# A change to a kernel

A Trainium2 kernel in raw Bass. Each change is traced through the code before it is run; then its result is given, and at the end why.

## The inputs

From the reference program:

~~~python
D_MODEL = 1024
BATCH = 1
SEQ = 256
DEPTH = 2
N_BRANCH = 4
MIX_W = D_MODEL // N_BRANCH
HEAD_DIM = 64
CONV_A_K = 31
NA_HEADS = MIX_W // HEAD_DIM
NA_ROWS = 8
NA_COLS = 16
GRID_W = 64
DIL_HEADS = MIX_W // HEAD_DIM
DIL_PAIRS = ((128, 1), (512, 4), (2048, 16))
SWA_Q_HEADS = MIX_W // HEAD_DIM
SWA_KV_HEADS = SWA_Q_HEADS // 2
SWA_WINDOW = 128
Q_BLOCK = 128
ROPE_THETA = 500000.0
ROPE_DIMS = HEAD_DIM // 4
D_FF = 2816
FFN_CONV_K = 3
EPS = 1e-6
NEG_INF = -1e30
IN_SIZES = (
    N_BRANCH * D_MODEL,
    2 * MIX_W,
    3 * NA_HEADS * HEAD_DIM,
    3 * DIL_HEADS * HEAD_DIM,
    SWA_Q_HEADS * HEAD_DIM,
    2 * SWA_KV_HEADS * HEAD_DIM,
)
N_IN = sum(IN_SIZES)
IN_SPLITS = [int(s) for s in np.cumsum(IN_SIZES)[:-1]]
DEPTH_2 = 1
CHUNK = 128
SSD_INNER = D_MODEL
SSD_HEADDIM = 64
SSD_HEADS = SSD_INNER // SSD_HEADDIM
SSD_GROUPS = 2
SSD_STATE = 128
SSD_CONV = 4
SSD_CONV_DIM = SSD_INNER + 2 * SSD_GROUPS * SSD_STATE
LRU_WIDTH = D_MODEL
LRU_BLOCKS = 4
def setup_inputs(seed=0):
    out = dict(first_inputs(seed))
    for name, value in second_inputs(seed + 1).items():
        if name != "x":
            out[name + "_2"] = value
    return out
def setup_inputs(seed=0):
    import zlib
    import numpy as np
    out = dict(_drawn_inputs(seed))
    spreads = {}
    factors = {'g_mix': 3.23,
     'gate_b': 8.0,
     'a_conv_b': 4.246,
     'a_ln_g': 3.628,
     'a_ln_b': 8.0,
     'na_qn': 8.0,
     'na_kn': 8.0,
     'na_rpb': 3.077,
     'dil_qn': 8.0,
     'dil_kn': 8.0,
     'swa_qn': 8.0,
     'swa_kn': 8.0,
     'swa_sink': 8.0,
     'ffn_conv_b': 4.457,
     'norm_mix_2': 3.556,
     'ssd_conv_b_2': 5.661,
     'ssd_norm_2': 29.068,
     'lru_conv_b_2': 8.386,
     'lru_b_a_2': 35.22,
     'lru_b_i_2': 50.322,
     'norm_ffn_2': 14.743,
     'ffn_conv_b_2': 21.062,
     'norm_final_2': 23.243,
     'ssd_d_2': 64.0}
    for name, (base, spread) in spreads.items():
        noise = np.random.default_rng([zlib.crc32(name.encode()), seed]).standard_normal(out[name].shape)
        drawn = base * np.exp(spread * noise) if base else spread * noise
        out[name] = __import__('jax').numpy.asarray(drawn.astype(out[name].dtype))
    for name, factor in factors.items():
        out[name] = (out[name] * factor).astype(out[name].dtype)
    return out
~~~

## The kernel

This version passes the check below. Parts that the changes do not touch are left out, as marked.

~~~python
from contextlib import ExitStack, contextmanager
import numpy as np
import concourse.bass as bass
from concourse import mybir
F32 = mybir.dt.float32
F32R = mybir.dt.float32r
ALU = mybir.AluOpType
ACT = mybir.ActivationFunctionType
AX = mybir.AxisListType.X
P = 128
T = 256
D = 1024
CH = D // P
DEPTH = 2
EPS = 1e-6
NEG = -1e30
RING = 4
HD = 64
ROPE = 16
NG1 = 4
QKT = 11
VT = 5
TAPS = 31
# ... lines 24 to 26 left out
GROUP_KEYS = ((2, 1), (1, 2), (0, 2))
# ... lines 28 to 36 stand in the diff
PAD1 = -UNITS1 % RING
# ... lines 38 to 46 stand in the diff
    (8, 10, 512, 64, 6), (9, 10, 512, 64, 7)]
def columns(widths):
    at, out = 0, {}
    for name, w in widths:
# ... lines 51 to 57 stand in the diff
RET_H = 4
# ... lines 59 to 76 left out
        self.n, self.loops, self.n_loops, self.last = {}, [], 0, None
    def value(self, sem, role, back=0):
        v = self.n.get((sem.name, role), 0) - back
        for reg, loop in self.loops:
            per = self.per_trip.get((loop, sem.name, role), 0)
            if per:
                v = reg * per + v
        return v
    def skip(self, sem, k=1, role="wait"):
        self.n[(sem.name, role)] = self.n.get((sem.name, role), 0) + k * STEP.get(sem.name, 1)
    def next(self, sem, k=1, role="wait"):
        self.skip(sem, k, role)
        return self.value(sem, role)
    def inc(self, sem, k=1):
        self.skip(sem, k, "made")
        self.last = sem
        return k * STEP.get(sem.name, 1)
    def made(self, sem, back=0):
        return self.value(sem, "made", back)
# ... lines 96 to 99 left out
        before = dict(self.n)
# ... lines 101 to 108 left out
def program(nc, t, per_trip, found, blocks=3):
    with ExitStack() as ctx:
        def sb(name, n, dt=F32):
            return ctx.enter_context(nc.sbuf_tensor(name, [P, n], dt))
        def signal(name, step=1):
            sem = ctx.enter_context(nc.semaphore(name))
            STEP[sem.name] = step
            return sem
        raw = [sb(f"raw{s}", D) for s in range(RING)]
        w_hi = [sb(f"w_hi{s}", D, F32R) for s in range(RING)]
        w_lo = [sb(f"w_lo{s}", D, F32R) for s in range(RING)]
        both = sb("both", 2 * CH * T, F32R)
        h_hi, h_lo = (both, 0), (both, 1)
        y_hi, y_lo = sb("y_hi", 2 * CH * T, F32R), sb("y_lo", 2 * CH * T, F32R)
# ... lines 123 to 125 left out
        common = sb("common", NK0)
# ... lines 127 to 138 left out
        prm = sb("prm", max(NP1, NP2))
        psum = ctx.enter_context(nc.psum_tensor("psum", [P, 8 * 512], F32))
        def a1(name, lo, n):
            return arena[:, A1[name] + lo:A1[name] + lo + n]
        def a2(name, lo, n, parts=P, table=A2):
            lo = lo + table[name]
            return arena[0:parts, lo:lo + n] if isinstance(lo, int) else arena[0:parts, bass.ds(lo, n)]
        def ar(name, lo, n, parts=P):
            return a2(name, lo, n, parts, A2R)
        def c2(name, lo, n, parts=P):
            return a2("consts", K2[name] + lo, n, parts)
        def p2(name, lo=0, n=1, parts=P):
            lo = lo + P2[name]
            return prm[0:parts, lo:lo + n] if isinstance(lo, int) else prm[0:parts, bass.ds(lo, n)]
        def seg(h):
# ... lines 154 to 159 stand in the diff
            heads = 2 * GROUP_TILES[g]
            return a1("gates", 16 * T, 1024).rearrange("p (r h d) -> p r h d", r=2, d=HD)[:, :, 0:heads]
# ... lines 162 to 165 left out
        def gain_rows(at, n=1):
# ... lines 167 to 169 left out
        def bank(b, lo=0, n=512):
            return psum[:, b * 512 + lo:b * 512 + lo + n]
        def tok(buf, half, lo=0, n=D):
            return buf[:, half * D + lo:half * D + lo + n]
        def slot(s):
            return bank(4 + s, 0, T)
        def turned_chunk(c, lo=0, n=T):
# ... lines 177 to 183 left out
        def raw_chunk(c, slots, lo=0, n=T):
# ... lines 185 to 187 left out
        def merged_turned(pair, c, lo=0, n=T):
            return bank(4 + pair[c % 2], c // 2 % 2 * T + lo, n)
        result = arena[:, 2 * CH * T:3 * CH * T]
        ident, ones, ones256 = (common[:, K0[n]:K0[n] + P] for n in ("ident", "ones", "ones256"))
        def part_of(buf, c, lo, n):
            whole, part = buf
            return whole[:, (2 * c + part) * T + lo:(2 * c + part) * T + lo + n]
        def chunk(buf, c, n=1):
            if isinstance(buf, tuple):
                return part_of(buf, c, 0, T)
            return buf[:, c * T:(c + n) * T] if isinstance(c, int) else buf[:, bass.ds(c * T, n * T)]
        raw_full = [signal(f"raw_full{s}", 16) for s in range(RING)]
        hi_ready, lo_ready = signal("hi_ready"), signal("lo_ready")
        unit_done = signal("unit_done")
        slot_free = signal("slot_free")
        act_free = signal("act_free")
# ... lines 204 to 210 stand in the diff
        acc_done = signal("acc_done")
# ... lines 212 to 223 left out
        yhi_ready, ylo_ready = signal("yhi_ready"), signal("ylo_ready")
        mixf_ready = signal("mixf_ready")
        fhi_ready, flo_ready = signal("fhi_ready"), signal("flo_ready")
# ... lines 227 to 245 left out
        branch_out, mt_ready, mhi_ready, mlo_ready = (signal(n) for n in ("branch_out", "mt_ready", "mhi_ready", "mlo_ready"))
        merged_ready, result_dve, result_act = signal("merged_ready"), signal("result_dve"), signal("result_act")
# ... lines 248 to 251 left out
        def _(sp):
# ... lines 253 to 259 left out
            def load_group(at, u, s):
# ... lines 261 to 267 left out
                unit = t["units"][at + first:at + first + step * (n - 1) + 1:step, :, lo:lo + D // n].rearrange("u p c -> p u c")
                sp.dma_start(raw[s][:, :].rearrange("p (u c) -> p u c", u=n), unit).then_inc(raw_full[s], d.inc(raw_full[s]))
            def load(index, s):
                sp.wait_ge(hi_ready, d.next(hi_ready))
                sp.wait_ge(lo_ready, d.next(lo_ready))
                unit = t["units"][index] if isinstance(index, int) else t["units"][bass.ds(index, 1)].rearrange("a p c -> p (a c)")
                sp.dma_start(raw[s][:, :], unit).then_inc(raw_full[s], d.inc(raw_full[s]))
            for s in range(RING):
                load_group(0, RING + s, s)
            sp.dma_start(ck("cos", 0, NK1 - K1["cos"]), t["consts1"][:, K1["cos"]:]).then_inc(consts1_full, d.inc(consts1_full))
            for layer in range(DEPTH):
# ... lines 279 to 293 stand in the diff
                    load(u + layer * PAD1, u % RING)
# ... lines 295 to 337 left out
        def _(act):
            d = Desk(act, "act", per_trip, found)
            units_hi = [0]
            def high(n=1):
                for _ in range(n):
                    if not d.loops and d.n.get((hi_ready.name, "made"), 0) >= total_units:
                        return
                    s = units_hi[0] % RING
                    units_hi[0] += 1
                    act.wait_ge(raw_full[s], d.next(raw_full[s]))
                    act.wait_ge(unit_done, d.next(unit_done, 1, "slot"))
                    act.activation(w_hi[s][:, :], raw[s][:, :], ACT.Copy).then_inc(hi_ready, d.inc(hi_ready))
# ... lines 350 to 426 left out
            def turned_scores(h):
                act.wait_ge(pt_ready, d.next(pt_ready))
                act.activation(a1("pts", h * 512, 512), bank(2), ACT.Copy).then_inc(pts_ready, d.inc(pts_ready))
            def y_high(p):
                act.wait_ge(o_ready, d.next(o_ready))
                act.activation(chunk(y_hi, PIECES[p][4]), bank(3, T, T), ACT.Copy).then_inc(yhi_ready, d.inc(yhi_ready))
            d.skip(unit_done, RING)
            act.dma_start(prm[:, :], t["params1"][0]).then_inc(params_full, d.inc(params_full))
            act.wait_ge(init, d.next(init))
            for layer in range(DEPTH):
                def load_params1():
                    if layer == 0:
                        high()
# ... lines 440 to 450 stand in the diff
                    high()
                    act.wait_ge(unit_done, d.next(unit_done))
                    act.activation(a1("sg", k * T, T), slot(2 + k), ACT.Sigmoid).then_inc(sg_ready, d.inc(sg_ready))
                act.activation(small[:, 57:58], small[:, 60:61], ACT.Sqrt)
                def spread_gains():
                    act.wait_ge(gain_out, d.next(gain_out))
                    if layer == 0:
                        act.wait_ge(consts1_full, 16)
                        act.wait_ge(gain_out, d.next(gain_out))
                        act.activation(ck("hstat", 0, 4 * ROPE), bank(2, 6 * HD, 4 * ROPE), ACT.Copy).then_inc(act_own, d.inc(act_own))
# ... lines 461 to 484 left out
                def turned_tiles(b, j, n):
                    act.wait_ge(qt_ready, d.next(qt_ready))
                    act.activation(a1("qk", j * T, n * T), bank(b, 0, n * T), ACT.Copy).then_inc(qk_ready, d.inc(qk_ready))
                high(4)
                spread_gains()
                for g in range(3):
# ... lines 491 to 493 left out
                    if g:
                        at = GROUP_AT[g - 1]
                        turned_tiles(0, at, 2)
# ... lines 497 to 524 stand in the diff
                        act.activation(a1("sg", 0, 2 * T), a1("conv", 0, 2 * T), ACT.Square).then_inc(sq_ready, d.inc(sq_ready))
                    if p == LN_AT + 2:
                        act.wait_ge(var_ready, d.next(var_ready))
                        act.activation(rows[:, :], bank(3, 0, T), ACT.Copy).then_inc(var_out, d.inc(var_out))
# ... lines 529 to 541 stand in the diff
                    else:
                        for k in range(2):
                            act.wait_ge(hf_ready, d.next(hf_ready))
                            act.activation(a1("sg", k * T, T), a1("conv", k * T, T), ACT.Silu,
                                           bias=prm[:, P1["ln_b"] + k:P1["ln_b"] + k + 1]).then_inc(act_own, d.inc(act_own))
# ... lines 547 to 585 stand in the diff
                    copy_low(k)
                def middle(j, b, k):
                    act.wait_ge(sum_ready, d.next(sum_ready))
                    cols = P1["ffn"] + 4 * k
                    at = (lambda o: prm[:, bass.ds(j * 8 + (cols + o), 1)])
                    act.activation(pre[:, (2 * b + k) * T:(2 * b + k + 1) * T], slot(2 * b + k), ACT.Identity,
                                   scale=at(1), bias=at(3)).then_inc(pre_ready, d.inc(pre_ready))
# ... lines 593 to 640 left out
            def next_slot():
                slots[0] += 1
                return (slots[0] - 1) % RING
# ... lines 644 to 893 left out
        def _(pe):
            d = Desk(pe, "pe", per_trip, found)
            n_units, n_slots = [0], [0]
            def next_slot():
                s = n_slots[0] % RING
                n_slots[0] += 1
                return s
            def mm3(out, hi, lo, r_hi, r_lo, start, stop, **kw):
                pe.matmul(out, hi, r_hi, start=start, stop=False, **kw)
                pe.matmul(out, lo, r_hi, start=False, stop=False, **kw)
                return pe.matmul(out, hi, r_lo, start=False, stop=stop, **kw)
            def blocks_of(w, k):
                return w[:, k * P:(k + 1) * P]
            def unit():
                s = n_units[0] % RING
                n_units[0] += 1
                pe.wait_ge(lo_ready, d.next(lo_ready))
                return s
            def linear_unit(src_hi, src_lo, first=None, free=slot_free):
                s = unit()
                o = slot(next_slot())
                if free is not None:
                    pe.wait_ge(free, d.next(free))
                for c in range(CH):
                    if first is not None:
                        pe.wait_ge(first, d.next(first))
                    last = mm3(o, blocks_of(w_hi[s], c), blocks_of(w_lo[s], c), chunk(src_hi, c), chunk(src_lo, c),
                               c == 0, c == CH - 1)
                last.then_inc(unit_done, d.inc(unit_done))
# ... lines 923 to 994 left out
                        at = A1["qk"] + TILE_AT[q_tile] * T + r * P
                        ak = A1["qk"] + TILE_AT[k_tile] * T
# ... lines 997 to 1019 left out
            def last_two_turning(hi, lo, c, ready):
                pair = []
                spare[:] = [(n_slots[0] + 2) % RING, (n_slots[0] + 3) % RING]
                def piece(half, g, k):
                    at, cols = (c + k) * T + half * P, slice(g * 512, (g + 1) * 512)
                    return mm3(bank(2 * half + g), hi[:, at:at + P], lo[:, at:at + P], w_hi[pair[k]][:, cols], w_lo[pair[k]][:, cols],
                               False, k == 1, skip_group_check=True)
                for half, g in ((0, 0), (0, 1), (1, 0)):
                    for k in range(2):
                        if half == g == 0:
                            pair.append(unit())
                            pe.wait_ge(ready, d.next(ready))
                        last = piece(half, g, k)
                    last.then_inc(acc_done, d.inc(acc_done))
                pe.wait_ge(slot_free, d.value(slot_free, "wait", -RING))
                pe.wait_ge(x_ready, d.next(x_ready, 2))
                turn_raw(0, range(CH))
                piece(1, 1, 0).then_inc(unit_done, d.inc(unit_done))
                pe.wait_ge(x_ready, d.next(x_ready))
                turn_raw(1, range(4)).then_inc(turned, d.inc(turned))
                piece(1, 1, 1).then_inc(unit_done, d.inc(unit_done))
# ... lines 1041 to 1084 left out
            for layer in range(DEPTH):
# ... lines 1086 to 1089 left out
                def group_unit(g, part):
                    s = unit()
                    if part == 0:
                        free = slot_free if g < 2 else act_free
                        pe.wait_ge(free, d.next(free, 2))
                        next_slot(), next_slot()
                    for half in range(2):
                        for c in range(2):
                            at = 2 * part + c, half * P, P
# ... lines 1099 to 1103 left out
                def turn_tiles(g, tiles, b):
                    for k, j in enumerate(tiles):
# ... lines 1106 to 1113 stand in the diff
                last.then_inc(gain_out, d.inc(gain_out))
# ... lines 1115 to 1130 left out
                pe.wait_ge(act_free, d.value(act_free, "wait", -1))
# ... lines 1132 to 1135 left out
                for p in range(len(PIECES)):
                    more = p + 1 < len(PIECES)
                    fill()
                    if p == 0:
# ... lines 1140 to 1145 stand in the diff
                        scores(p + 1)
                    fill()
                    if p:
                        pe.wait_ge(yhi_ready, d.next(yhi_ready))
                        pe.wait_ge(ylo_ready, d.next(ylo_ready))
# ... lines 1151 to 1155 left out
                        pe.wait_ge(var_out, d.next(var_out))
# ... lines 1157 to 1164 stand in the diff
                    if p == LN_AT:
                        for k in range(2):
                            last = pe.matmul(bank(3, 0, T), ones256, a1("conv", k * T, T), start=(k == 0), stop=(k == 1))
                        last.then_inc(mean_ready, d.inc(mean_ready))
                    if p == LN_AT + 1:
                        pe.wait_ge(sq_ready, d.next(sq_ready))
                        for k in range(2):
# ... lines 1172 to 1208 stand in the diff
                feed_forward(FF1 - 2)
                last_two(f_hi, f_lo, 0, flo_ready)
            turn_norm()
            linear_unit(h_hi, h_lo, hlo_ready)
            for _ in range(3):
                linear_unit(h_hi, h_lo)
# ... lines 1215 to 1432 left out
        def _(dve):
# ... lines 1434 to 1522 left out
                        dve.tensor_scalar(bank(3, k * T, T), u, prm[:, w:w + 1], prm[:, P1["conv_b"] + k:P1["conv_b"] + k + 1], ALU.mult, ALU.add)\
# ... lines 1524 to 1561 left out
                dve.tensor_tensor(a1("sc", (2 * (p % 2) + h) * 512, 512).rearrange("p (r k) -> p r k", r=2), bank(h).rearrange("p (r k) -> p r k", r=2),
                                  small[:, c + 4:c + 6].to_broadcast([P, 2, T]), ALU.mult).then_inc(sc_ready, d.inc(sc_ready))
# ... lines 1564 to 1583 left out
            for layer in range(DEPTH):
                norm(P1["g_mix"], new_params=True)
                for k in range(2):
                    dve.wait_ge(sg_ready, d.next(sg_ready))
                    lo = k * (T + TAPS - 1) + TAPS // 2
# ... lines 1589 to 1595 stand in the diff
                        i = next(taps, None)
# ... lines 1597 to 1605 left out
                def rope(g):
# ... lines 1607 to 1622 left out
                    for half in range(2):
                        dve.wait_ge(vec, d.made(vec, 1))
                        dve.tensor_tensor(whole[half], whole[half], other[half], ALU.add).then_inc(vec, d.inc(vec))
                def keys(g):
                    first, n_keys = GROUP_KEYS[g][0], 2 * GROUP_KEYS[g][1]
                    dve.wait_ge(vec, d.made(vec))
                    for half in range(2):
                        part = group_bank(g, half)[:, first * P:first * P + n_keys * HD].rearrange("p (h d) -> p h d", d=HD)
# ... lines 1631 to 1636 stand in the diff
                dve.wait_ge(gain_ready, d.next(gain_ready))
# ... lines 1638 to 1651 left out
                for p in range(len(PIECES)):
                    if p + 1 < len(PIECES):
                        softmax_scores(p + 1)
                    else:
                        dve.wait_ge(sd_ready, d.next(sd_ready))
                        dve.reciprocal(rstd[:, :], rows[:, :]).then_inc(vec, d.inc(vec))
                        dve.wait_ge(d.last, d.made(d.last))
# ... lines 1659 to 1664 stand in the diff
                        dve.wait_ge(yhi_ready, d.next(yhi_ready))
                        dve.tensor_tensor(chunk(y_lo, 0, 2), a1("sg", 0, 2 * T), chunk(y_hi, 0, 2).bitcast(F32), ALU.subtract)\
                            .then_inc(ylo_ready, d.inc(ylo_ready))
# ... lines 1668 to 1670 left out
                    if p == LN_AT:
                        dve.wait_ge(mean_ready, d.next(mean_ready))
# ... lines 1673 to 1705 stand in the diff
                    buf = [pre[:, (2 * b + k) * T:(2 * b + k + 1) * T] for k in range(2)]
                    up = 2 * b + 1
                    here = bank(3, 0, T) if first else low_part(up)[0]
# ... lines 1709 to 1712 left out
                    def last_tap(k, dst, done):
                        dve.scalar_tensor_tensor(dst[:, 0:T - 1], slot(2 * b + k)[:, 1:T], at(k, 2), buf[k][:, 0:T - 1], ALU.mult, ALU.add)\
                            .then_inc(done, d.inc(done))
# ... lines 1716 to 1754 left out
            def next_slot():
                slots[0] += 1
                return (slots[0] - 1) % RING
# ... lines 1758 to 1850 left out
                dve.tensor_copy(a2("qk", b * T, T), slot(s)).then_inc(slot_free, d.inc(slot_free))
# ... lines 1852 to 1859 left out
                dve.tensor_copy(a2("qk", (RING + q) * T, T), slot(s)).then_inc(slot_free, d.inc(slot_free))
# ... lines 1861 to 1943 left out
                dve.tensor_tensor(a2("qk", c * T, T), a2("qk", c * T, T), c2("cos", 0, T), ALU.mult)\
# ... lines 1945 to 1948 left out
                dve.tensor_tensor(a2("qk", c * T, T), a2("qk", c * T, T), tmp, ALU.add)\
# ... lines 1950 to 2052 left out
    common = np.zeros((P, NK0), np.float32)
# ... lines 2054 to 2056 left out
    k1 = np.zeros((P, NK1), np.float32)
    part = np.arange(P)
# ... lines 2059 to 2081 left out
def cols(w, order):
    w = w[:, order]
    return w.reshape(CH, P, -1, P).transpose(2, 1, 0, 3).reshape(-1, P, D)
# ... lines 2085 to 2090 stand in the diff
    return v.reshape(-1, P).T
def interleave(*parts):
    return np.stack(parts, 1).reshape(-1, *parts[0].shape[1:])
def lag2(pairs, acc):
    out = []
    for j in range(len(pairs)):
        out += list(pairs[j])
        if j >= 2:
            out.append(acc[j - 2])
    return out + [acc[-2], acc[-1]]
def block1_layout(a):
    units, params, bias = [], [], []
# ... lines 2103 to 2108 left out
    swa_heads = np.concatenate([np.arange(64) + 64 * h for h in (0, 2, 1, 3)])
# ... lines 2110 to 2125 stand in the diff
        units.append(np.zeros((PAD1, P, D), np.float32))
        p = np.zeros((P, NP1), np.float32)
        def put(name, m):
# ... lines 2129 to 2135 stand in the diff
        put("ln_g", per_part(a["a_ln_g"][l]))
        put("ln_b", per_part(a["a_ln_b"][l]))
        gains = ["na_qn"] * 2 + ["na_kn"] * 2 + ["dil_qn"] * 2 + ["dil_kn"] * 2 + ["swa_qn"] * 2 + ["swa_kn"]
        put("qk_g", np.stack([np.tile(a[g][l], 2) for g in gains], 1))
# ... lines 2140 to 2148 left out
def constants2():
    k = np.zeros((P, NK2), np.float32)
    part, q = np.arange(P), np.arange(T)
    k[part ^ 1, K2["perm"] + part] = 1.0
    inv = np.float32(1.0) / (np.float32(10000.0) ** np.linspace(0.0, 1.0, 64, dtype=np.float32))
    ang = q.astype(np.float32)[None, :] * inv[part // 2][:, None]
    k[:, K2["cos"]:K2["cos"] + T] = np.cos(ang)
    k[:, K2["sin"]:K2["sin"] + T] = np.sin(ang) * np.where(part % 2, 1, -1)[:, None]
    back = np.concatenate([q[None, :] - part[:, None], (q[None, P:] - part[:, None] - P)], 1)
    k[:, K2["causal"]:K2["causal"] + W15] = back >= 0
    for h in range(RET_H):
        log_gamma = np.log(1.0 - 2.0 ** (-5.0 - h))
        k[:, K2["decay"] + h * W15:K2["decay"] + (h + 1) * W15] = np.where(back >= 0, np.exp(np.maximum(back, 0) * log_gamma), 0) * P ** -0.5
        k[:, K2["hot"] + h * RET_H + h] = 1.0 / (2 * P)
    for h in range(HEADS):
        k[h, K2["sel"] + h * P:K2["sel"] + (h + 1) * P] = 1.0
    return k
# ... lines 2166 to 2168 left out
    z, xbc, dt, ly, lx, qk, v, g, gates = (cols(w, np.arange(lo, hi)) for lo, hi in (
        (o[0], o[1]), (o[1], o[2]), (o[2], o[2] + P), (o[3], o[4]), (o[4], o[5]), (o[5], o[7]), (o[7], o[8]), (o[8], o[9]), (o[9], o[10])))
# ... lines 2171 to 2173 left out
    wb = [cols(m, np.arange(D)) for m in a["w_branch_2"][0]]
    gb = [interleave(gates[n * CH:(n + 1) * CH], wb[n]) for n in range(3)]
    wo = rows_of(a["w_o_2"][0])
# ... lines 2177 to 2179 left out
    units = [lx, dt, xbc, interleave(lru, qk[:4]), qk[4:], ly, gb[1], v, z, g, gb[0], gb[2], wo, ff]
    p = np.zeros((P, NP2), np.float32)
    def put(name, m):
        p[:m.shape[0], P2[name]:P2[name] + m.shape[1]] = m
# ... lines 2184 to 2199 left out
def kernel(**inputs):
# ... lines 2201 to 2203 left out
    units, params1, bias1 = block1_layout(a)
    units2, params2 = block2_layout(a)
# ... lines 2206 to 2212 stand in the diff
             for n, v in arrays.items()}
        t["out"] = nc.dram_tensor("out", (D, T), F32, kind="ExternalOutput").ap()
# ... lines 2215 to 2221 left out
~~~

## The check

Each version is built for the chip and then run in the instruction-level simulator with its race detector on. The run must end, and the outputs must be finite and agree with the reference within bounds. A version can fail by a data race, a semaphore race, a deadlock, NaN or inf, wrong values, a read of memory that it has not written, or a refusal by the build. The simulator fills memory that was never written with NaN and refuses most reads of bytes that still belong to an earlier tile.

## Change 1, to the kernel above

~~~diff
--- before.py
+++ after.py
@@ -28,9 +28,7 @@
 GROUP_ROPE = ((1, 2), (3, 1), (0, 4))
 GROUP_AT = (0, 3, 7)
 TILE_AT = {0: 0, 5: 1, 10: 2, 1: 3, 2: 4, 3: 5, 4: 6, 6: 7, 7: 8, 8: 9, 9: 10}
-LAG = 3
 LN_AT = 2
-LATE_GATES = 2
 SCALE = 0.125
 UNITS1 = 4 + QKT + VT + 4 * CH + 2 * CH + 3 * FF1
 UNITS_BEFORE = 4 + QKT + VT
@@ -38,9 +36,8 @@
 REAL = DEPTH * UNITS1
 SWA_TILE = 8
 SPARE1, SPARE2 = (2, 3), (3, 0)
-BRANCH_AT = (0, 1, 2, 4, 6, 8, 10, 12)
-OUT_AT = (3, 5, 7, 9, 11, 13, 14, 15)
-BRANCH_ORDER = [*BRANCH_AT[:LAG + 1]] + [k for c in range(CH - LAG - 1) for k in (OUT_AT[c], BRANCH_AT[c + LAG + 1])] + [*OUT_AT[CH - LAG - 1:]]
+MIX_ORDER = [(n, g) for g in range(2) for n in (1, 2, 0, 3)]
+GATES_SUMMED = ((0,), (1,), (2, 3), (4,), (5,), (6, 7))
 PIECES = [
     (0, 2, 0, 64, 2), (1, 3, 128, 64, 3),
     (4, 6, 256, 64, 4), (5, 7, 384, 64, 5),
@@ -51,7 +48,7 @@
         out[name] = at
         at += w
     return out, at
-P1, NP1 = columns([("g_mix", CH), ("g_ffn", CH), ("gate_b", 4 * CH), ("conv_w", 2 * TAPS), ("conv_b", 2),
+P1, NP1 = columns([("g_mix", CH), ("g_ffn", CH), ("conv_w", 2 * TAPS), ("conv_b", 2),
                    ("ln_g", 2), ("ln_b", 2), ("qk_g", QKT), ("sink", 4), ("ffn", 8 * FF1)])
 SSD_T = 12
 HEADS, GROUPS = 16, 2
@@ -154,6 +151,13 @@
             return a2("seg", h % 4 * W15, W15) if h % 4 < 3 else pre[:, 0:W15]
         def ck(name, lo, n, parts=P):
             return arena[0:parts, A1["consts"] + K1[name] + lo:A1["consts"] + K1[name] + lo + n]
+        def gate_home(k, half):
+            n, g = MIX_ORDER[k]
+            return a1("gates", half * 4 * D + n * D + g * 512, 512)
+        def mixed_tokens(half, lo, n):
+            return a1("qk", half * D + lo, n)
+        def mixed_turned(g, pair, k, lo=0, n=T):
+            return bank(4 + pair[k // 2] if g else 2 + k // 2, k % 2 * T + lo, n)
         def group_bank(g, half):
             return bank(4 + 2 * (g % 2) + half)
         def group_squares(g):
@@ -204,7 +208,8 @@
         x_in = [signal(f"x_in{q}", 16) for q in range(4)]
         loaded, consts1_full = signal("loaded", 16), signal("consts1_full", 16)
         params_full = signal("params_full", 16)
-        bias_full = signal("bias_full", 16)
+        bias_full, gate_b_full = signal("bias_full", 16), signal("gate_b_full", 16)
+        gate_sum, tanh_ready = signal("gate_sum"), signal("tanh_ready")
         init = signal("init")
         vec, act_own = signal("vec"), signal("act_own")
         gate_done = signal("gate_done")
@@ -279,15 +284,13 @@
                 at = layer * (UNITS1 + PAD1)
                 mixed = UNITS_BEFORE + 4 * CH
                 done = 0 if layer else 2 * RING
-                branches = [mixed + k for k in BRANCH_ORDER]
-                order = list(range(mixed - 2)) + branches[:2] + [mixed - 2, branches[2], mixed - 1] + branches[3:]
-                for u in range(done, len(order)):
+                for u in range(done, mixed + 2 * CH):
                     s = (layer * UNITS1 + u) % RING
                     if RING <= u < UNITS_BEFORE:
                         load_group(at, u, s)
                     else:
-                        load(at + order[u], s)
-                first, end = layer * UNITS1 + len(order), (layer + 1) * UNITS1
+                        load(at + u, s)
+                first, end = layer * UNITS1 + mixed + 2 * CH, (layer + 1) * UNITS1
                 ahead = -first % RING
                 groups = (end - first - ahead) // RING
                 for u in range(first, first + ahead):
@@ -440,11 +443,11 @@
                     else:
                         act.dma_start(prm[:, :], t["params1"][layer]).then_inc(params_full, d.inc(params_full))
                 norm(load_params1, P1["g_mix"], 2, True, 0 if layer else 1)
-                act.activation(prm[:, P1["gate_b"]:P1["gate_b"] + 4 * CH], prm[:, P1["gate_b"]:P1["gate_b"] + 4 * CH], ACT.Copy, scale=0.5)\
-                    .then_inc(act_own, d.inc(act_own))
-                act.wait_ge(d.last, d.made(d.last))
                 act.dma_start(a1("bias", 0, 4 * 2 * T), t["bias1"][layer])\
                     .then_inc(bias_full, d.inc(bias_full))
+                def load_gate_bias(n):
+                    act.dma_start(a1("gates", n * D, D), t["gate_b1"][layer:layer + 1, n * D:(n + 1) * D].broadcast_to([P, D]))\
+                        .then_inc(gate_b_full, d.inc(gate_b_full))
                 high()
                 d.skip(unit_done, 2)
                 for k in range(2):
@@ -497,28 +500,27 @@
                         turned_tiles(1, at + 2, GROUP_TILES[g - 1] - 2)
                     high()
                     queries(g)
+                    load_gate_bias(g)
                     high()
                 act.activation(small[:, 62:63], small[:, 60:61], ACT.Exp)
                 act.wait_ge(unit_done, d.next(unit_done, 4))
                 for half in range(2):
                     last = act.activation(a1("v", half * VT * P, 4 * P), group_bank(3, half), ACT.Copy)
                 last.then_inc(act_free, d.inc(act_free, 2))
+                load_gate_bias(3)
                 high()
                 exps(0, 0)
                 turned_tiles(2, GROUP_AT[2], 2)
-                gate_tiles = [0]
-                def gate():
-                    g = gate_tiles[0]
-                    gate_tiles[0] += 1
-                    late = g - 4 * CH + LATE_GATES
-                    act.wait_ge(unit_done, d.next(unit_done))
-                    act.activation(a1("gates", g * T, T), slot((UNITS_BEFORE + g) % RING) if late < 0 else bank(late, 0, T), ACT.Tanh, scale=0.5,
-                                   bias=prm[:, P1["gate_b"] + g:P1["gate_b"] + g + 1]).then_inc(act_free, d.inc(act_free))
-                gate()
+                def gates(k):
+                    for half in (1, 0):
+                        act.wait_ge(gate_sum, d.next(gate_sum))
+                        last = act.activation(gate_home(k, half), gate_home(k, half), ACT.Tanh, scale=0.5)
+                    last.then_inc(tanh_ready, d.inc(tanh_ready))
                 exps(0, 1)
                 turned_tiles(2, GROUP_AT[2] + 2, 2)
                 for p in range(len(PIECES)):
                     more = p + 1 < len(PIECES)
+                    summed_before = GATES_SUMMED[p - 1] if p else ()
                     high()
                     if p == LN_AT + 1:
                         act.wait_ge(hf_ready, d.next(hf_ready))
@@ -529,13 +531,14 @@
                     if not more:
                         act.activation(rows[:, :], rows[:, :], ACT.Sqrt, bias=small[:, 60:61]).then_inc(sd_ready, d.inc(sd_ready))
                         act.activation(small[:, 61:62], small[:, 60:61], ACT.Silu)
-                    gate()
+                    for k in summed_before[:1]:
+                        gates(k)
                     high()
                     turned_scores(0)
-                    gate()
-                    high()
+                    high(1 if more else 2)
                     turned_scores(1)
-                    gate()
+                    for k in summed_before[1:]:
+                        gates(k)
                     high()
                     if more:
                         exps(p + 1, 0)
@@ -547,39 +550,29 @@
                         act.wait_ge(d.last, d.made(d.last))
                         act.activation(chunk(y_hi, 0, 2), a1("sg", 0, 2 * T), ACT.Copy).then_inc(yhi_ready, d.inc(yhi_ready))
                     y_high(p)
-                    gate()
                     high()
                     if more:
                         exps(p + 1, 1)
-                        gate()
                 def feed_high(b, *homes):
                     n = T // len(homes)
                     for k, home in enumerate(homes):
                         act.wait_ge(mixf_ready, d.next(mixf_ready))
                         act.activation(f_hi[:, b * T + k * n:b * T + (k + 1) * n], home[:, k * n:(k + 1) * n], ACT.Copy)\
                             .then_inc(fhi_ready, d.inc(fhi_ready))
-                def mixed_high(c):
-                    act.wait_ge(mixf_ready, d.next(mixf_ready))
-                    act.activation(chunk(y_hi, CH + c), bank(7 - 2 * (c % 2), 0, T), ACT.Copy, scale=0.5)\
-                        .then_inc(fhi_ready, d.inc(fhi_ready))
-                mixed_high(0)
+                def mixed_highs(g, pair):
+                    act.wait_ge(mt_ready, d.next(mt_ready))
+                    for k in range(4):
+                        act.activation(chunk(y_hi, CH + 4 * g + k), mixed_turned(g, pair, k), ACT.Copy, scale=0.5)\
+                            .then_inc(fhi_ready, d.inc(fhi_ready))
+                gates(6)
                 high()
-                d.skip(unit_done, 2)
-                gate()
-                high()
-                mixed_high(1)
-                high()
-                mixed_high(2)
-                d.skip(unit_done)
-                gate()
-                high(2)
-                mixed_high(3)
-                high()
-                for c in range(4, CH):
-                    high(2)
-                    mixed_high(c)
-                high(2)
-                d.skip(unit_done, 2 * CH - 3)
+                gates(7)
+                high(4)
+                mixed_highs(0, None)
+                high(7)
+                mixed_highs(1, (0, 1))
+                high(3)
+                d.skip(unit_done, 4 * CH + 2 * CH)
                 late_norm(P1["g_ffn"], SPARE1, (0, 1))
                 def taken_low(k):
                     act.wait_ge(unit_done, d.next(unit_done))
@@ -1106,8 +1099,22 @@
                         for half in range(2):
                             last = pe.transpose(bank(b, k * T + half * P, P), group_tokens(g, half, j * P, P), ident)
                     last.then_inc(qt_ready, d.inc(qt_ready))
+                parts = iter(range(4 * len(MIX_ORDER)))
+                pair = []
                 def fill():
-                    linear_unit(h_hi, h_lo, free=act_free)
+                    k, part = divmod(next(parts), 4)
+                    s = unit()
+                    if part == 0:
+                        free = act_free if k < 2 else slot_free
+                        pe.wait_ge(free, d.next(free, 2))
+                        pair[:] = [next_slot(), next_slot()]
+                    for half in range(2):
+                        for c in range(2):
+                            at = 2 * part + c, half * P, P
+                            last = mm3(bank(4 + pair[half]), part_of(h_hi, *at), part_of(h_lo, *at),
+                                       w_hi[s][:, c * 512:(c + 1) * 512], w_lo[s][:, c * 512:(c + 1) * 512],
+                                       part == 0 and c == 0, part == 3 and c == 1)
+                    last.then_inc(unit_done, d.inc(unit_done))
                 for k in range(6):
                     last = pe.matmul(bank(2, k * HD, HD), prm[:, P1["qk_g"] + 2 * k:P1["qk_g"] + 2 * k + 1].to_broadcast([P, P]), ident[:, 0:HD],
                                      start=True, stop=True)
@@ -1140,6 +1147,8 @@
                         pe.wait_ge(qk_ready, d.next(qk_ready))
                     turn_scores(p, 0)
                     fill()
+                    if not more:
+                        fill()
                     pe.wait_ge(pts_ready, d.next(pts_ready))
                     turn_scores(p, 1)
                     if more:
@@ -1157,8 +1166,7 @@
                     pe.wait_ge(pts_ready, d.next(pts_ready))
                     attend(p)
                     fill()
-                    if more:
-                        fill()
+                    fill()
                     if p in (LN_AT, LN_AT + 1):
                         pe.wait_ge(yhi_ready, d.value(yhi_ready, "wait", -1))
                         pe.wait_ge(ylo_ready, d.value(ylo_ready, "wait", -1))
@@ -1172,37 +1180,43 @@
                             last = pe.matmul(bank(3, 0, T), ones256, a1("sg", k * T, T), start=(k == 0), stop=(k == 1))
                         last.then_inc(var_ready, d.inc(var_ready))
                 d.skip(hf_ready, 2)
-                pe.wait_ge(yhi_ready, d.next(yhi_ready, 2))
-                pe.wait_ge(ylo_ready, d.next(ylo_ready, 2))
-                def branch_unit(free):
+                def branch_unit(n):
                     s = unit()
-                    pe.wait_ge(free, d.next(free, 2))
-                    pair = [next_slot(), next_slot()]
-                    for n in range(NG1):
-                        o = bank(4 + pair[n // 2], n % 2 * T, T)
-                        for c in (2 * n, 2 * n + 1):
-                            last = mm3(o, blocks_of(w_hi[s], c), blocks_of(w_lo[s], c), chunk(y_hi, c), chunk(y_lo, c),
-                                       c == 2 * n, c == 2 * n + 1)
+                    pe.wait_ge(slot_free, d.next(slot_free, 2))
+                    pair = next_slot(), next_slot()
+                    for half in range(2):
+                        for c in range(2):
+                            at = (2 * n + c) * T + half * P
+                            last = mm3(bank(4 + pair[half]), y_hi[:, at:at + P], y_lo[:, at:at + P],
+                                       w_hi[s][:, c * 512:(c + 1) * 512], w_lo[s][:, c * 512:(c + 1) * 512], c == 0, c == 1)
                     last.then_inc(unit_done, d.inc(unit_done))
                 def out_unit(c):
                     s = unit()
-                    pe.wait_ge(flo_ready, d.next(flo_ready))
+                    pe.wait_ge(flo_ready, d.next(flo_ready, 4) if c == 0 else d.value(flo_ready, "wait") if c < 4 else d.next(flo_ready))
                     token_rows(s, y_hi, y_lo, CH + c, 0, first=(c == 0))
                     token_rows(s, y_hi, y_lo, CH + c, 1, first=(c == 0)).then_inc(unit_done, d.inc(unit_done))
-                def late_gate(b):
-                    s = unit()
-                    for c in range(CH):
-                        last = mm3(bank(b, 0, T), blocks_of(w_hi[s], c), blocks_of(w_lo[s], c), chunk(h_hi, c), chunk(h_lo, c), c == 0, c == CH - 1)
-                    last.then_inc(unit_done, d.inc(unit_done))
-                for c in range(LAG + 1):
-                    branch_unit(act_free if c < 2 else slot_free)
-                    if c in (1, 2):
-                        late_gate(c - 1)
-                pe.wait_ge(act_free, d.next(act_free, LATE_GATES))
-                for c in range(LAG + 1, CH):
-                    out_unit(c - LAG - 1)
-                    branch_unit(slot_free)
-                for c in range(CH - LAG - 1, CH - 2):
+                def turn_mixed(g):
+                    pe.wait_ge(merged_ready, d.next(merged_ready))
+                    pair = None
+                    if g:
+                        pe.wait_ge(slot_free, d.next(slot_free, 2))
+                        pair = next_slot(), next_slot()
+                    for k in range(4):
+                        for half in range(2):
+                            last = pe.transpose(mixed_turned(g, pair, k, half * P, P), mixed_tokens(half, g * 512 + k * P, P), ident)
+                    last.then_inc(mt_ready, d.inc(mt_ready))
+                for k in range(4):
+                    if MIX_ORDER[k][0] in (0, 3):
+                        pe.wait_ge(yhi_ready, d.next(yhi_ready))
+                        pe.wait_ge(ylo_ready, d.next(ylo_ready))
+                    branch_unit(MIX_ORDER[k][0])
+                branch_unit(MIX_ORDER[4][0])
+                turn_mixed(0)
+                for k in range(5, 8):
+                    branch_unit(MIX_ORDER[k][0])
+                    out_unit(k - 5)
+                turn_mixed(1)
+                for c in range(3, CH - 2):
                     out_unit(c)
                 next_slot(), next_slot()
                 last_two_turning(y_hi, y_lo, 2 * CH - 2, flo_ready)
@@ -1589,7 +1603,7 @@
                     dve.tensor_tensor(a1("u", lo, T), slot(k), a1("sg", k * T, T), ALU.mult)\
                         .then_inc(slot_free if k else vec, d.inc(slot_free if k else vec, RING if k else 1))
                 dve.wait_ge(slot_free, d.made(slot_free))
-                d.skip(unit_done, RING + QKT + VT + 4 * CH - LATE_GATES)
+                d.skip(unit_done, RING + QKT + VT)
                 taps = iter(range(TAPS))
                 def conv_taps(n):
                     for _ in range(n):
@@ -1631,6 +1645,15 @@
                         out = group_tokens(g, half, first * P, n_keys * HD).rearrange("p (h d) -> p h d", d=HD)
                         last = dve.tensor_tensor(out, part, head_factors(rstd, g)[:, half, 2 * first:2 * first + n_keys].to_broadcast([P, n_keys, HD]), ALU.mult)
                     last.then_inc(kn_ready, d.inc(kn_ready))
+                def gate_sums(k):
+                    dve.wait_ge(unit_done, d.next(unit_done, 4))
+                    if k == 0:
+                        dve.wait_ge(gate_b_full, d.next(gate_b_full, 4))
+                    for half in (1, 0):
+                        dve.tensor_tensor(gate_home(k, half), bank(4 + 2 * (k % 2) + half), gate_home(k, 0), ALU.add)\
+                            .then_inc(gate_sum, d.inc(gate_sum))
+                    dve.wait_ge(gate_sum, d.made(gate_sum))
+                    dve.sem_inc(slot_free, d.inc(slot_free, 2))
                 conv_taps(10)
                 dve.wait_ge(consts1_full, 16)
                 dve.wait_ge(bias_full, d.next(bias_full))
@@ -1659,6 +1682,7 @@
                         for k in range(2):
                             dve.scalar_tensor_tensor(a1("conv", k * T, T), a1("conv", k * T, T), prm[:, P1["ln_g"] + k:P1["ln_g"] + k + 1], rstd[:, :], ALU.mult, ALU.mult)\
                                 .then_inc(hf_ready, d.inc(hf_ready))
+                        gate_sums(GATES_SUMMED[p][0])
                     if p + 1 < len(PIECES):
                         weights(p + 1, 0)
                     else:
@@ -1673,33 +1697,42 @@
                         for k in range(2):
                             dve.tensor_tensor(a1("conv", k * T, T), a1("conv", k * T, T), bank(3, 0, T), ALU.subtract)\
                                 .then_inc(hf_ready if k else vec, d.inc(hf_ready if k else vec))
-                dve.wait_ge(act_free, d.next(act_free, 8 + 4 * CH - LATE_GATES))
-                def mix(c):
-                    b = c % 2
-                    one, two = bank(6 - 2 * b), bank(7 - 2 * b)
-                    gat = a1("gates", c * 4 * T, 4 * T)
-                    part = a1("sc", b * 512, 512)
+                    for k in GATES_SUMMED[p] if p + 1 < len(PIECES) else GATES_SUMMED[p][1:]:
+                        gate_sums(k)
+                def mix(k):
+                    n, g = MIX_ORDER[k]
+                    first = k % 4 == 0
+                    pair = [2 * (k % 2), 2 * (k % 2) + 1]
                     dve.wait_ge(unit_done, d.next(unit_done))
-                    dve.scalar_tensor_tensor(part, gat[:, 0:512], 1.0, one, ALU.add, ALU.mult).then_inc(vec, d.inc(vec))
-                    dve.scalar_tensor_tensor(two, gat[:, 512:1024], 1.0, two, ALU.add, ALU.mult).then_inc(vec, d.inc(vec))
-                    dve.wait_ge(d.last, d.made(d.last))
-                    dve.tensor_tensor(part[:, T:2 * T], two[:, T:2 * T], part[:, T:2 * T], ALU.add).then_inc(vec, d.inc(vec))
-                    dve.tensor_tensor(two[:, 0:T], two[:, 0:T], part[:, 0:T], ALU.add).then_inc(vec, d.inc(vec))
-                    dve.wait_ge(d.last, d.made(d.last))
-                    dve.tensor_tensor(two[:, 0:T], two[:, 0:T], part[:, T:2 * T], ALU.add).then_inc(mixf_ready, d.inc(mixf_ready))
-                    dve.wait_ge(fhi_ready, d.next(fhi_ready))
-                    dve.scalar_tensor_tensor(chunk(y_lo, CH + c), two[:, 0:T], 0.5, chunk(y_hi, CH + c).bitcast(F32), ALU.mult, ALU.subtract)\
-                        .then_inc(flo_ready, d.inc(flo_ready))
+                    dve.wait_ge(tanh_ready, d.next(tanh_ready))
+                    for half in range(2):
+                        here = bank(4 + pair[half])
+                        out = mixed_tokens(half, g * 512, 512) if first else here
+                        dve.scalar_tensor_tensor(out, gate_home(k, half), 1.0, here, ALU.add, ALU.mult).then_inc(vec, d.inc(vec))
+                    if not first:
+                        for half in range(2):
+                            dve.wait_ge(vec, d.made(vec, 1))
+                            part = mixed_tokens(half, g * 512, 512)
+                            done = merged_ready if half and k % 4 == 3 else vec
+                            dve.tensor_tensor(part, part, bank(4 + pair[half]), ALU.add).then_inc(done, d.inc(done))
                     dve.wait_ge(d.last, d.made(d.last))
                     dve.sem_inc(slot_free, d.inc(slot_free, 2))
-                for c in range(CH):
-                    if c == CH - 1:
-                        dve.wait_ge(act_free, d.next(act_free, LATE_GATES))
-                    mix(c)
-                    if c in (1, 2) or LAG <= c < CH - 1:
-                        d.skip(unit_done, 1)
-                d.skip(unit_done, LAG - 1)
-                d.skip(unit_done, 1)
+                def mixed_lows(g, pair):
+                    for k in range(4):
+                        dve.wait_ge(fhi_ready, d.next(fhi_ready))
+                        dve.scalar_tensor_tensor(chunk(y_lo, CH + 4 * g + k), mixed_turned(g, pair, k), 0.5, chunk(y_hi, CH + 4 * g + k).bitcast(F32), ALU.mult, ALU.subtract)\
+                            .then_inc(flo_ready, d.inc(flo_ready))
+                    if g:
+                        dve.wait_ge(flo_ready, d.made(flo_ready))
+                        dve.sem_inc(slot_free, d.inc(slot_free, 2))
+                for k in range(len(MIX_ORDER)):
+                    mix(k)
+                    if k == 4:
+                        mixed_lows(0, None)
+                    if k in (5, 6):
+                        d.skip(unit_done)
+                mixed_lows(1, (0, 1))
+                d.skip(unit_done, CH - 3)
                 late_norm(P1["g_ffn"], SPARE1)
                 def ffn(j, b, first=False, last=False):
                     at = (lambda k, o: prm[:, bass.ds(j * 8 + (P1["ffn"] + 4 * k + o), 1)])
@@ -2085,6 +2118,9 @@
 def cols_by_two(w, order):
     w = w[:, order]
     return w.reshape(2, CH // 2, P, -1, 2 * P).transpose(3, 0, 2, 1, 4).reshape(-1, P, D)
+def cols_by_four(w, order):
+    w = w[:, order]
+    return w.reshape(4, 2, P, -1, 4 * P).transpose(3, 0, 2, 1, 4).reshape(-1, P, D)
 def rows_of(w):
     return w.reshape(-1, P, D)
 def per_part(v):
@@ -2110,16 +2146,16 @@
     for l in range(DEPTH):
         w = a["w_in"][l]
         o = np.cumsum([0, 4096, 512, 768, 768, 256, 256])
-        gate_order = np.arange(4096).reshape(4, CH, P).transpose(1, 0, 2).ravel()
+        gate_order = np.concatenate([n * D + g * 512 + np.arange(512) for n, g in MIX_ORDER])
         na, dil, sq, kv = o[2], o[3], o[4], o[5]
         qk = np.concatenate([na + np.arange(512), dil + np.arange(512), sq + swa_heads, kv + np.arange(128)])
         v = np.concatenate([na + 512 + np.arange(256), dil + 512 + np.arange(256), kv + 128 + np.arange(128)])
-        units += [cols(w, o[1] + np.arange(512)), cols(w, qk), cols_by_two(w, v[:-P]), cols(w, v[-P:]), cols(w, gate_order)]
+        units += [cols(w, o[1] + np.arange(512)), cols(w, qk), cols_by_two(w, v[:-P]), cols(w, v[-P:]), cols_by_four(w, gate_order)]
         wb = a["w_branch"][l].copy().reshape(4, 256, D)
         wb[3] = wb[3][swa_heads]
-        wb = wb.reshape(4 * 2, P, CH, P).transpose(2, 1, 0, 3).reshape(CH, P, D)
+        wb = [wb[n, :, g * 512:(g + 1) * 512].reshape(2, P, 512).transpose(1, 0, 2).reshape(P, D) for n, g in MIX_ORDER]
         wo = rows_of(a["w_out"][l])
-        units.append(np.stack(lag2([(u,) for u in wb], wo)))
+        units.append(np.stack([*wb[:5], wb[5], wo[0], wb[6], wo[1], wb[7], *wo[2:]]))
         up = cols(a["w_up"][l], np.arange(2 * 2816))
         down = rows_of(a["w_down"][l])
         units.append(np.stack(lag2([(up[j], up[FF1 + j]) for j in range(FF1)], down)))
@@ -2129,7 +2165,6 @@
             p[:, P1[name]:P1[name] + m.shape[1]] = m
         put("g_mix", per_part(a["g_mix"][l]))
         put("g_ffn", per_part(a["g_ffn"][l]))
-        put("gate_b", per_part(a["gate_b"][l].reshape(-1)[gate_order]))
         cw = a["a_conv_w"][l]
         put("conv_w", np.concatenate([cw[:, :P].T, cw[:, P:].T], 1))
         put("conv_b", per_part(a["a_conv_b"][l]))
@@ -2206,7 +2241,7 @@
     units += units2
     common, k1 = constants()
     arrays = {"x": np.ascontiguousarray(a["x"][0].T), "units": np.ascontiguousarray(np.concatenate(units)),
-              "params1": params1, "bias1": np.ascontiguousarray(bias1), "common": common, "consts1": k1, "params2": params2, "consts2": constants2()}
+              "params1": params1, "gate_b1": np.ascontiguousarray(a["gate_b"].reshape(DEPTH, -1)), "bias1": np.ascontiguousarray(bias1), "common": common, "consts1": k1, "params2": params2, "consts2": constants2()}
     def build(per_trip, found):
         nc = bacc.Bacc("TRN2", target_bir_lowering=False, num_devices=1)
         t = {n: nc.dram_tensor(f"in_{n}", v.shape, mybir.dt.from_np(v.dtype), kind="ExternalInput").ap()
~~~

### Trace

1. Hunks in order.
- Constants: `LAG`, `LATE_GATES` and the branch orders go. `MIX_ORDER` has 8 (n, g) entries and `GATES_SUMMED` is new. `gate_b` leaves `prm`.
- Helpers: `gate_home` (arena "gates"), `mixed_tokens` (arena "qk"), `mixed_turned` (banks 2-3, or slots).
- Signals: `gate_b_full`, `gate_sum`, `tanh_ready`.
- SP: units load in straight order.
- ACT: prm scaling and its wait go. Bias DMAs into "gates", `gates(k)`, `mixed_highs`, new places for `high`.
- PE: `fill` becomes token-major over four units and two banks. `branch_unit(n)` and `turn_mixed` are new; the late gates go.
- DVE: `gate_sums`, new `mix`, `mixed_lows`.
- Host: `cols_by_four`, branch weight layout, unit order, `gate_b1`.

2. Weight shapes. `reshape(4, 2, P, -1, 512).transpose(3, 0, 2, 1, 4)` gives tile, part, row, c, column. `fill` uses feature chunk `2 * part + c` and columns `c * 512`, which agrees. There are 8 tiles of 4 parts, so 32 units = 4*CH. The branch weight is [P, c, 512] against y chunk `2 * n + c`, and the swa permutation of `wb[3]` is kept. The host tail is wb0..4, wb5, wo0, wb6, wo1, wb7, wo2 onward. PE runs branch 0-4, 5, out0, 6, out1, 7, out2, out3 onward. These are equal.

3. Does the number of fills reach 32? The old ACT side took 1 + 5*6 - 1 = 30 gates before its two late ones, so PE had 30 fills, one of them before the loop. The new code makes the fifth unconditional and adds one at p=5: 1 + 30 + 1 = 32. The iterator ends exactly.

4. Slots. The old ACT read `slot((UNITS_BEFORE + g) % RING)` with UNITS_BEFORE = 20, so gates begin at slot 0. Gate k takes pair 2*(k%2), which is what `gate_sums` reads in banks 4-7. Sixteen slots later the branches start at 0. Branches 4, 5, 6, 7 take (0,1), (2,3), (0,1), (2,3), and `turn_mixed(1)` takes (0,1), as `mixed_lows(1, (0, 1))` says. After the two skipped slots the counter is 36 ≡ 0, so `spare` is (2,3) = SPARE1.

5. `act_free`: the old DVE wait counted 8 + 30, so the groups give 8. PE takes 4 for groups 2 and 3 and 4 for gates 0 and 1. The total is exact. `slot_free`: increments are 16 (sums) + 16 (mixes) + 2 (lows) = 34. Waits are 12 (gates 2-7) + 16 + 2 = 30. The surplus of 4 equals the old 16 - 12, which `last_two_turning` asks for with `-RING`. Branch 0 is released by sum 6, branch 2 by mix 0, and `turn_mixed(1)` by mix 6, each the last reader of the same pair.

6. Can the slower release of slots make a cycle? Gate units are 20-51. Unit 28 (third fill of p=1) needs sum 0, at DVE's end of p=0, which needs unit 23. Unit 36 (first fill of p=3) needs sum 2; DVE then waits for unit 35, the last fill of p=2. Unit 44 (p=4) needs sum 4, which needs 39. Unit 48 (third fill of p=5) needs sum 5, which needs 43. Sum 6 needs 47, the second fill of p=5. No sum needs a PE step behind its own release.

7. ACT order. Taking 24 highs before the loop (the number that fits the old pacing), p=5 runs high 49-54. High 52 needs unit 48 done, and PE does 48 before the second turn. High 53 needs 49. High 54 needs 50, after `attend`. Behind the loop high 55 needs 51, highs 56-59 need branches 0-3, highs 60-66 need 56-62, all ahead of `turn_mixed(1)`, and highs 67-69 need 63-65. The old tail had 16 highs; the new has 1 + 4 + 7 + 3 = 15, plus the one added in the loop.

8. `unit_done` books. DVE: 20 + 32 + 8 + 2 + 5 = 67; old 50 + 8 + 6 + 2 + 1 = 67. Mix 5 waits for unit 57, the skip passes 58, mix 6 waits for 59, mix 7 for 61. ACT: old 32 + 2 + 1 + 13 = 48, new `4 * CH + 2 * CH` = 48.

9. Gate data. `gate_home(k, 1)` is written first, reading the bias at `gate_home(k, 0)`; half 0 is then overwritten in place. The order (1, 0) preserves the bias. ACT's tanh waits per `gate_sum`, half 1 then half 0, so it cannot touch half 0 before the sum lands. The four DMAs total 64 and DVE waits for all 64, so no partial count is relied on. They fill columns 0-4095; `group_squares` begins at 16*T = 4096. The half-1 home for n=0 starts there and is used at k=2, late. tanh(0.5(x+b)) and the later 0.5 match the former maths.

10. Is y ready for each branch? The order is n = 1, 2, 0, 3. Pieces 0-4 are waited for in the loop and cover chunks 2-6. The next `yhi_ready` is the conv pair (n=0), then piece 5 (n=3); each is waited for just before its unit.

11. `mix`: the first product goes to "qk", 2048 columns of 11*T = 2816. `unit_done` of unit 52 comes after PE's last score matmul, so no reader remains. Later trips wait `made(vec, 1)` twice, covering product 0 then product 1. For k%4 == 3 the second add raises `merged_ready`; the first add precedes it on VectorE's strict FIFO, as the Trainium skill's page on the tensor engine has it. Each DVE operation has at most one PSUM input.

12. Banks 2 and 3. `turn_mixed(0)` follows the last `ylo_ready` wait, so `y_high` and DVE have left bank 3, and bank 2's reader is covered by `pts_ready`. `out_unit(0)` restarts banks 0-3, but waits `flo_ready` 4, which follows all high and low reads. Waits 4, 5, 6, 7, 8 match eight increments.

13. Could ACT and DVE meet in a bank? `mixed_turned` puts k=0 and k=1 in bank 2. DVE's low of k=0 needs one `fhi_ready` while ACT reads k=1. These are reads only. The PSUM page of the Trainium skill says that on silicon reads against reads collide too. There is no write in the pair, so values and data order are intact. Whether the detector counts a read pair is not shown.

14. Left unseen: the homes of `group_tokens` and of norm scratch (against the earlier bias DMAs), and block 2's waits on `merged_ready`, `mt_ready` and `act_free`, whose per-engine books this change shifts. If DVE waits `act_free` there, its book is lower. The lines are not printed, so no fault follows.

15. Weighing. Counts, slots, shapes and release order close. The riskiest new access is the transpose into banks 2 and 3 ahead of the output accumulation, closed by `pe.wait_ge(flo_ready, d.next(flo_ready, 4) if c == 0 ...`. The read pair in one bank is the main doubt, followed by the unseen aliases. The forecast is that the version passes.

Verdict before the run: it passes the check (chance of passing: 66 in 100).

### Result

The version failed with a data race.

~~~text
PsumBankConflict: PSUM bank conflict (core 0): DVE READ(psum) and the earlier Activation READ(psum) both use PSUM bank 2, partitions 0-31, and nothing orders them: the earlier instruction is Activation instruction #190 and engine DVE is only synchronized with Activation instructions through #189.
Prior Instruction I-1451 : ACT Activation out=[dt.float32r@y_hi_set+2304:[[4096, 128], [1, 256]]] in=[dt.float32@psum_set+1280:[[4096, 128], [1, 256]], 0, 0.5, 0] func=ActivationFunctionType.Copy  update:S[fhi_ready]++1
Current Instruction I-11408 : DVE TensorScalarPtr wait:S[fhi_ready]>=1 out=[dt.float32r@y_lo_set+2048:[[4096, 128], [1, 256]]] in=[dt.float32@psum_set+1024:[[4096, 128], [1, 256]], 0.5, dt.float32@y_hi_set+2048:[[4096, 128], [1, 256]]] op0=AluOpType.mult reverse0=False op1=AluOpType.subtract reverse1=False apply_transpose=False is_tensor_scalar_addr=False is_scalar_tensor_tensor=True is_tensor_tensor_scan=False negate_second_output=False  update:S[flo_ready]++1
~~~

## Trying a fix

Step 13 found this pair: the message's DVE read at psum+1024 is k=0 of `mixed_lows`, waiting for `fhi_ready` 1, and Activation #190 at psum+1280 is k=1 of `mixed_highs`, both in bank 2. The DVE must wait for both copies of a bank, in both calls.

~~~diff
--- before.py
+++ after.py
@@ -1720,5 +1720,6 @@
                 def mixed_lows(g, pair):
                     for k in range(4):
-                        dve.wait_ge(fhi_ready, d.next(fhi_ready))
+                        if k % 2 == 0:
+                            dve.wait_ge(fhi_ready, d.next(fhi_ready, 2))
                         dve.scalar_tensor_tensor(chunk(y_lo, CH + 4 * g + k), mixed_turned(g, pair, k), 0.5, chunk(y_hi, CH + 4 * g + k).bitcast(F32), ALU.mult, ALU.subtract)\
                             .then_inc(flo_ready, d.inc(flo_ready))
~~~

The waits become 2, 4, 6 and 8, so the DVE enters each bank after both ACT copies from it, while ACT may read only the next bank. Each call still takes four counts, which ACT raises without waiting for the DVE, so no cycle arises. The remaining risk is a second fault further on that the first one hid, in left-out lines that share `act_free`, `merged_ready` or the arena homes. Chance of passing: 77 in 100.

The patched version failed with a data race.

~~~text
RaceCondition: Single-core race (core 0)
WRITE(arena) without proper synchronization with prior op WRITE(arena) which is DVE instruction #1147, but this WRITE is only synchronized with DVE instructions through #1144.
Prior Instruction I-13147 : DVE TensorScalarPtr wait:S[act_free]>=4 out=[dt.float32@arena_set+4096:[[22496, 128], [1, 512]]] in=[dt.float32@arena_set+4096:[[22496, 128], [1, 512]], 1, dt.float32@arena_set:[[22496, 128], [1, 512]]] op0=AluOpType.add reverse0=False op1=AluOpType.mult reverse1=False apply_transpose=False is_tensor_scalar_addr=False is_scalar_tensor_tensor=True is_tensor_tensor_scan=False negate_second_output=False  update:S[conv_done]++1
[cut]
~~~

### A second try, on top of the first

The bank conflict is gone; a fault it hid now shows. The prior op, I-13147, is a DVE `TensorScalarPtr` that waits for `act_free` 4 and writes arena+4096. The other write is cut; likely it is the ACT write that this wait was meant to follow. The change deleted the DVE's `act_free` waits: 38 and 2 per layer, against 8 group and 32 gate increments. ACT still makes the 8 group increments, with nothing on the DVE counting them. After two layers the semaphore stands at 16 and the DVE's book at 0, so its first later wait asks for 4, not 20, and passes early. The PE's book is right: 4 for groups and 4 for gates. The DVE's book needs 8 per layer. A skip supplies them, beside the `unit_done` skip before `late_norm`.

~~~diff
--- before.py
+++ after.py
@@ -1735,4 +1735,5 @@
                 mixed_lows(1, (0, 1))
                 d.skip(unit_done, CH - 3)
+                d.skip(act_free, 8)
                 late_norm(P1["g_ffn"], SPARE1)
                 def ffn(j, b, first=False, last=False):
~~~

With 8 skipped in each layer the failing wait becomes 20, that is 16 from the two layers and 4 made by ACT afterwards, so it holds the DVE until the intended increments land. The count cannot exceed what ACT makes if the old books closed, as 40 against 40 suggests. The risk is a like shift in an unprinted wait on `merged_ready` or `mt_ready`, raised now in the first block too, by an engine that takes none there. Chance of passing: 80 in 100.

The patched version passed the check.

The run passed, which confirms both hunks together for the check; neither was passed alone, and the patched version was not run on a chip. The pair of waits cures the bank conflict, and the skip restores the count. What is given up is the overlap of a bank's first low part with its second high copy (k=0 with k=1, k=2 with k=3), which was the fault itself. "The DVE must wait for both copies of a bank": not the only cure, since ACT could wait for the low part instead. The second try guessed at the cut write. The DVE wait in the message and the four ACT increments before it also stand in left-out lines of the second block, so the sum of 16 and 4 is inferred from the wait for 4 and from the diff; the pass agrees with it.

## Why change 1 failed

The rule for the first fault stands in the Trainium skill's PSUM page and in the message: two engines may not touch one bank and 32-partition quadrant unordered, reads against reads included. Before the change `mixed_high(c)` waited for a `mixf_ready` that `mix(c)` raises behind the low part of c-1, so ACT's next copy came after that read. A chip would be harmed if the two overlapped: that page measures `PSUM_COLLISION`, status 1004 and mostly wrong reader data. This kernel was not run on one.

The rule for the second fault: an increment that is ordered neither after a wait nor after the increments which the wait is meant to see belongs in the waiting engine's book, whether waited for or skipped. An absolute wait made from a book that is too low can be met by older increments alone, and then it does not order the engine behind the increments it was meant for. Before the change `d.next(act_free, 8 + 4 * CH - LATE_GATES)` and `d.next(act_free, LATE_GATES)` counted all 40 of a layer.

The trace in hindsight. Step 13 found the exact pair and dismissed it: "There is no write in the pair, so values and data order are intact." The page it cited says the opposite: colliding readers mostly get wrong data. It then said "Whether the detector counts a read pair is not shown". That is true of the printed check, but the page's rule alone made the unordered pair a fault to forecast on. Step 15 carried the pair as the main doubt yet forecast a pass. Step 12's count of `flo_ready` is right but orders only PE's later write, not the two readers.

Step 14 came close to the second fault too: "If DVE waits `act_free` there, its book is lower." It then concluded that "no fault follows" because the lines are not printed. Unprinted lines leave the question open; they do not answer it. The diff shows both DVE waits removed with nothing put in their place, while ACT still makes 8 increments per layer. Step 5 closed the book of `act_free` for PE alone, and the DVE's needed the same count.

The recounts in steps 3, 7 and 8 hold, as does step 5's for PE.

To carry over. When a change lets two engines use one PSUM bank, as when it packs several tiles into the bank, list which tile each engine may be reading or writing at the same time. Two unordered accesses by different engines to one bank and quadrant are a conflict even with disjoint columns and no write. When a change deletes waits, balance the semaphore's book for each engine that may wait on it later, not only for those that still wait here.
